# A change to a kernel

A Trainium2 kernel in Tile for eight cores. Each change is traced through the code before it is run; then its result is given, and at the end why.

## The inputs

From the reference program:

~~~python
D_MODEL = 1024
BATCH = 1
SEQ = 1024
DEPTH = 1
GRID_W = 64
CTX_LEN = 256
RET_HEADS = 8
RET_DK = 64
RET_DV = 64
RET_W = RET_HEADS * RET_DK
RET_VW = RET_HEADS * RET_DV
RET_CHUNK = 128
NA_HEADS = 8
NA_DH = 64
NA_W = NA_HEADS * NA_DH
NA_WIN_H = 8
NA_WIN_W = 16
D_FF = 4 * D_MODEL
ROPE_BASE = 10000.0
EPS = 1e-6
NEG_INF = -1e30
IN_COLS = 2 * RET_W + 2 * RET_VW + 3 * NA_W + 2 * D_MODEL
SPLIT_AT = (RET_W, 2 * RET_W, 2 * RET_W + RET_VW, 2 * RET_W + 2 * RET_VW,
            2 * RET_W + 2 * RET_VW + NA_W, 2 * RET_W + 2 * RET_VW + 2 * NA_W,
            2 * RET_W + 2 * RET_VW + 3 * NA_W)
kernel_name = 'hybrid_retention_natten_dit_block'
_drawn_inputs = setup_float32
def setup_float32(seed: int = 0) -> dict:
    key = jax.random.key(0)
    ks = jax.random.split(key, 18)
    def nrm(k, shape, s):
        return jax.random.normal(k, shape, jnp.float32) * s
    base_logit = jnp.asarray(np.log(2.0 ** (5 + np.arange(RET_HEADS)) - 1.0), jnp.float32)
    return {
        'x': nrm(ks[0], (BATCH, SEQ, D_MODEL), 1.0),
        'c': nrm(ks[1], (BATCH, D_MODEL), 1.0),
        'ctx': nrm(ks[2], (BATCH, CTX_LEN, D_MODEL), 1.0),
        'c_ctx': nrm(ks[3], (D_MODEL,), 1.0),
        'w_ada': nrm(ks[4], (DEPTH, D_MODEL, 6 * D_MODEL), 0.5 * D_MODEL ** -0.5),
        'b_ada': nrm(ks[5], (DEPTH, 6 * D_MODEL), 0.02),
        'norm_pre_mix': 1.0 + nrm(ks[6], (DEPTH, D_MODEL), 0.02),
        'norm_post_mix': 1.0 + nrm(ks[7], (DEPTH, D_MODEL), 0.02),
        'norm_pre_ffn': 1.0 + nrm(ks[8], (DEPTH, D_MODEL), 0.02),
        'norm_post_ffn': 1.0 + nrm(ks[9], (DEPTH, D_MODEL), 0.02),
        'w_in': nrm(ks[10], (DEPTH, D_MODEL, IN_COLS), D_MODEL ** -0.5),
        'ret_decay_logit': base_logit[None, None, :] + nrm(ks[11], (DEPTH, 2, RET_HEADS), 0.05),
        'w_ret_out': nrm(ks[12], (DEPTH, RET_VW, D_MODEL), RET_VW ** -0.5),
        'na_rpb': nrm(ks[13], (DEPTH, NA_HEADS, 2 * NA_WIN_H - 1, 2 * NA_WIN_W - 1), 0.02),
        'w_na_out': nrm(ks[14], (DEPTH, NA_W, D_MODEL), NA_W ** -0.5),
        'w_o': nrm(ks[15], (DEPTH, D_MODEL, D_MODEL), D_MODEL ** -0.5),
        'w_ff1': nrm(ks[16], (DEPTH, D_MODEL, D_FF), D_MODEL ** -0.5),
        'w_ff2': nrm(ks[17], (DEPTH, D_FF, D_MODEL), D_FF ** -0.5),
    }
def setup_float32(seed=0):
    import zlib
    import numpy as np
    out = dict(_drawn_inputs(seed))
    spreads = {}
    factors = {'norm_pre_mix': 4.958,
     'norm_post_mix': 22.74,
     'norm_pre_ffn': 30.889,
     'norm_post_ffn': 32.518,
     'na_rpb': 30.199}
    for name, (base, spread) in spreads.items():
        noise = np.random.default_rng([zlib.crc32(name.encode()), seed]).standard_normal(out[name].shape)
        drawn = base * np.exp(spread * noise) if base else spread * noise
        out[name] = __import__('jax').numpy.asarray(drawn.astype(out[name].dtype))
    for name, factor in factors.items():
        out[name] = (out[name] * factor).astype(out[name].dtype)
    return out
def setup_inputs():
    return {k: jnp.asarray(v).astype(jnp.bfloat16) for k, v in setup_float32(0).items()}
~~~

## The kernel

This version passes the check below. Parts that the changes do not touch are left out, as marked.

~~~python
import numpy as np
import ml_dtypes
import concourse.bass as bass
from concourse import mybir
from concourse.libnrt import PhysicalAddress, get_dma_mask_from_physical, logical_to_physical_core_id
BF = mybir.dt.bfloat16
F32 = mybir.dt.float32
ACTF = mybir.ActivationFunctionType
ALU = mybir.AluOpType
AX = mybir.AxisListType
GROUPS = [list(range(8))]
P = 128
BIG = 1e30
OFF = {
    "rbs": 51200,
    "ycat": 57856,
# ... lines 17 to 24 left out
    "wc": 31744,
    "w1_4": 32768,
    "wgf": 36864,
    "nbi": 40960,
    "w1_5": 40960,
    "nbe0": 42752,
    "nbe1": 44288,
    "nbe6": 45824,
    "nbe7": 47360,
# ... lines 34 to 42 stand in the diff
    "rt": 57856,
    "nb": 59904,
    "v1": 61952,
# ... lines 46 to 51 stand in the diff
    "x1": 67584,
    "kst": 67584,
    "x2": 69632,
    "tk": 16384,
    "x3": 71680,
    "x4": 73728,
    "w2_01": 73728,
    "qk": 74752,
    "x5": 75776,
    "kw": 77824,
    "x6": 77824,
    "qT": 79872,
    "x7": 79872,
    "qfb": 81920,
    "c0": 81920,
    "w2_02": 81920,
    "kT": 83968,
    "c1": 83968,
    "wada1": 86016,
    "gs": 86016,
    "wada2": 90112,
    "w2_03": 90112,
    "w2_10": 98304,
    "xT": 98304,
    "w2_11": 106496,
    "w2_12": 114688,
    "w7": 114688,
    "wg": 122880,
    "w2_13": 122880,
    "xcT": 126976,
# ... lines 82 to 102 left out
def _tables():
# ... lines 104 to 106 left out
    row = (tok // 64).astype(np.float32)
# ... lines 108 to 117 left out
    jr = np.stack([127 - idx, idx], 1).astype(np.float32)
    cr = np.stack([255 - idx, idx, 127 - idx, idx + 128], 1).astype(np.float32)
# ... lines 120 to 123 left out
    cm = np.where(ok, 0.0, BIG).astype(np.float32)
    cf = np.concatenate([A, B, E, jr, cr, cm], 1).astype(np.float32)
    return np.eye(P).astype(ml_dtypes.bfloat16), cb, cf, sel
def kernel(tc, ins, outs):
# ... lines 128 to 137 left out
    w_ada = ins["w_ada"][0].rearrange("(k p) f -> p k f", p=P)
    out = outs[0][0]
    pid = nc.sync.partition_id()
    sync_dep = mybir.DependencyInfo(mybir.DependencyClass.Sync, mybir.DependencyReason.DATA)
    def after(dma, inst):
        tc.add_manual_dep(dma.ins, inst.ins.name, sync_dep, reason="pace")
# ... lines 144 to 150 left out
    ):
        def T(name, shape, dt):
            return mp.tile(shape, dt, name=name, offset=OFF[name])
        def big():
            return pp.tile([P, 1024], F32, name="big", tag="big")
        def mm():
            return pp.tile([P, 512], F32, name="mm", tag="mm")
        def tp():
            return pp.tile([P, 8, P], BF, name="tp", tag="tp")
        def flat(ap):
            return ap.rearrange("p a b -> p (a b)")
        cb = p.tile([P, cb_np.shape[1]], BF, name="cb")
        cf = p.tile([P, cf_np.shape[1]], F32, name="cf")
        identt = p.tile([P, P], BF, name="ident")
        ident = identt[:]
        cosd = cb[:, 0:512].rearrange("p (t h) -> p t h", h=64)
        sind = cb[:, 512:1024].rearrange("p (t h) -> p t h", h=64)
        tA, tB, tE = cf[:, 0:128], cf[:, 128:256], cf[:, 256:384]
        jr, cr, cm = cf[:, 384:386], cf[:, 386:390], cf[:, 390:454]
        ag1 = p.tile([P, 8, 4], F32, name="ag1")
        m2 = p.tile([P, 8, 4], F32, name="m2")
        G = p.tile([P, 8, 256], BF, name="G")
        yT = p.tile([P, 8, P], BF, name="yT")
        cc_cm = tc.collective(replica_groups=GROUPS, shared_outs=[ag1[:], m2[:], G[:], yT[:]], sems=4)
        cc = cc_cm.__enter__()
        def send(i, dst, src, **kw):
            return cc.remote_dma_broadcast_einops(dst, src, remote_sem=cc.sems[i], **kw)
# ... lines 178 to 180 left out
        v1b = T("v1b", [24, P], BF)
        lg = p.tile([P, 2], BF, name="lg")
        rp = T("rp", [16, P], BF)
        ones = p.tile([P, P], BF, name="ones")
        nc.gpsimd.memset(ones[:], 1.0)
        nc.gpsimd.memset(rp[:], 0.0)
        neghalf = p.tile([P, 8], F32, name="neghalf")
        nc.gpsimd.memset(neghalf[:], -0.5)
        nc.sync.dma_start(out=v1[0:8, :], in_=ins["c"][0].rearrange("(k p) -> k p", p=P))
        nc.scalar.dma_start(out=identt[:], in_=id_d[:])
        nc.sync.dma_start(out=v1[8:16, :], in_=ins["c_ctx"].rearrange("(k p) -> k p", p=P))
        xt = []
        def loadx(i, eng=nc.sync):
            t = T(f"x{i}" if i < 8 else f"c{i - 8}", [P, 1024], BF)
            eng.dma_start(out=t[:], in_=x[i * P:(i + 1) * P, :] if i < 8 else ins["ctx"][0][(i - 8) * P:(i - 7) * P, :])
            xt.append(t)
        loadx(0, nc.scalar)
# ... lines 198 to 213 stand in the diff
        loadw(6, 3)
        def spin(n, w=512):
            d = big()
            for _ in range(n):
                nc.tensor.matmul(d[:, 0:w], lhsT=ones[:], rhs=ones[:].unsqueeze(1).to_broadcast([P, w // P, P]), start=True, stop=True)
        ssx = p.tile([P, 10], F32, name="ssx")
        rsx = p.tile([P, 10], F32, name="rsx")
        xT = T("xT", [P, 8, 1024], BF)
        xcT = T("xcT", [P, 8, 256], BF)
        def xprep(i):
            pt = tp()
            for b in range(8):
                nc.tensor.transpose(pt[:, b, :], xt[i][:, b * P:(b + 1) * P], ident)
            nc.vector.tensor_copy(xT[:, :, i * P:(i + 1) * P] if i < 8 else xcT[:, :, (i - 8) * P:(i - 7) * P], pt[:])
        def stats(i):
            sq = wk.tile([P, 1024], BF, name="sq", tag="sq")
            nc.scalar.activation(out=sq[:], in_=xt[i][:], func=ACTF.Square, scale=1.0 / 32, accum_out=ssx[:, i:i + 1])
            nc.gpsimd.tensor_scalar(out=rsx[:, i:i + 1], in0=ssx[:, i:i + 1], scalar1=1e-6, scalar2=None, op0=ALU.add)
            nc.gpsimd.tensor_tensor(out=rsx[:, i:i + 1], in0=rsx[:, i:i + 1], in1=neghalf[:, 0:1], op=ALU.pow)
        warm = p.tile([P, 1], F32, name="warm")
        nc.scalar.activation(out=warm[:], in_=ones[:, 0:1], func=ACTF.Tanh)
        spin(4)
        pv = tp()
        nc.tensor.transpose(pv[:, 0, 0:16], v1[:], ident[0:16, 0:16])
# ... lines 238 to 240 left out
        nc.scalar.activation(out=th[:], in_=vc[:, 0:16], func=ACTF.Tanh, scale=0.5)
        nc.vector.tensor_scalar(out=th[:], in0=th[:], scalar1=0.5, scalar2=0.5, op0=ALU.mult, op1=ALU.add)
        sil = p.tile([P, 16], F32, name="sil")
        nc.vector.tensor_tensor(out=sil[:], in0=th[:], in1=vc[:, 0:16], op=ALU.mult)
        sl = p.tile([P, 4, 8], BF, name="sl")
        silv = sil[:].rearrange("p (l k) -> p l k", l=2)
        nc.vector.tensor_copy(sl[:, 0:2, :], silv)
        nc.vector.tensor_tensor(out=sl[:, 2:4, :], in0=silv, in1=sl[:, 0:2, :], op=ALU.subtract)
        xprep(0)
        lf = p.tile([P, 2], F32, name="lf")
        ax = p.tile([P, 2], F32, name="ax")
        u = p.tile([P, 2], F32, name="u")
        nc.scalar.activation(out=ax[:], in_=lg[:], func=ACTF.Abs)
        nc.scalar.activation(out=u[:], in_=ax[:], func=ACTF.Exp, scale=-1.0)
        nc.vector.tensor_scalar(out=u[:], in0=u[:], scalar1=1.0, scalar2=None, op0=ALU.add)
        nc.scalar.activation(out=ax[:], in_=u[:], func=ACTF.Ln)
        nc.vector.tensor_scalar(out=lf[:], in0=lg[:], scalar1=0.0, scalar2=None, op0=ALU.min)
        nc.scalar.activation(out=warm[:], in_=ones[:, 0:1], func=ACTF.Tanh)
        pa = mm()
        for j in range(2):
            for k in range(8):
                nc.tensor.matmul(pa[:, 4 * j:4 * j + 4], lhsT=wada1[:, k, j * P:(j + 1) * P], rhs=sl[:, :, k], start=(k == 0), stop=(k == 7))
# ... lines 263 to 266 left out
        am_ = nc.vector.tensor_tensor(out=am[:], in0=pav[:, :, 0:2], in1=pav[:, :, 2:4], op=ALU.add)
        n_ = send(0, ag1[:], flat(am[:]), repeat="R p c -> S p R c")
        recv(0, n_, ag1[:])
        xprep(1)
        pv = tp()
        nc.tensor.transpose(pv[:, 0, 0:24], v1b[:], ident[0:24, 0:24])
        nc.vector.tensor_copy(vc[:, 16:40], pv[:, 0, 0:24])
        spin(2)
# ... lines 275 to 281 stand in the diff
        dmask = p.tile([P, P], BF, name="dmask")
        qdec = p.tile([P, P], BF, name="qdec")
        g128 = p.tile([P, 1], F32, name="g128")
        kd = p.tile([P, 6], F32, name="kd")
        kde = p.tile([P, 6], F32, name="kde")
        nc.vector.memset(ln8[:], float(-np.log(8.0)))
        nc.vector.tensor_tensor(out=lf[:], in0=lf[:], in1=ax[:], op=ALU.subtract)
        nc.vector.tensor_copy(lv[0:64, :], lf[0:64, 0:1])
        nc.vector.tensor_copy(lv[64:128, :], lf[64:128, 1:2])
        for i in range(4, 6):
            loadx(i)
        loadw(0, 4)
        loadw(1, 5)
        nc.sync.dma_start(out=cb[:], in_=cb_d[:])
        for i in range(6, 10):
            loadx(i)
        sel = T("D", [20, 10, P], BF)
# ... lines 299 to 317 stand in the diff
        w2 = {}
        pace = []
        def paced(dma):
            if len(pace) > 1:
                after(dma, pace[-2])
            pace.append(dma)
            return dma
# ... lines 325 to 327 left out
        def loadw2(n, q):
            w2[n, q] = T(f"w2_{n}{q}", [P, 8, 512], BF)
            return paced(nc.sync.dma_start(out=w2[n, q][:], in_=w2v[:, q * 8:q * 8 + 8, n * 512:(n + 1) * 512]))
        wm = T("wm", [P, 8, 1024], BF)
        paced(nc.sync.dma_start(out=wm[0:64], in_=ins["w_ret_out"][0].rearrange("(h p) f -> p h f", p=64)))
        paced(nc.sync.dma_start(out=wm[64:128], in_=ins["w_na_out"][0].rearrange("(h p) f -> p h f", p=64)))
        wo = T("wo", [P, 8, 1024], BF)
        wov = ins["w_o"][0].rearrange("(k p) f -> p k f", p=P)
        for i in range(2):
            paced(nc.sync.dma_start(out=wo[:, 4 * i:4 * i + 4, :], in_=wov[:, 4 * i:4 * i + 4, :]))
        xown = p.tile([P, 1024], BF, name="xown")
        nc.sync.dma_start(out=xown[:], in_=x[bass.ds(pid * P, P), :])
        for i in range(2):
            loadw1(i)
        tk = T("tk", [P, 8, 5, 64], BF)
        wf = T("wf", [P, 8, 7, 64], BF)
        wc = T("wc", [P, 8, 5, 64], BF)
        wgf = T("wgf", [P, 8, 256], BF)
        bb = p.tile([P, 320], BF, name="bb")
        def tokproj(t):
            ps = mm()
            for k in range(8):
                nc.tensor.matmul(ps[:, 0:320], lhsT=xT[:, k, t * P:(t + 1) * P], rhs=flat(wf[:, k, 2:7, :]), start=(k == 0), stop=(k == 7))
            nc.vector.scalar_tensor_tensor(out=flat(tk[:, t]), in0=ps[:, 0:320], scalar=rsx[:, t:t + 1], in1=bb[:], op0=ALU.mult, op1=ALU.add)
# ... lines 352 to 354 left out
        sg = p.tile([P, 8, 64], BF, name="sg")
        tg = wk.tile([P, 8, 64], BF, name="tg", tag="gp")
        qk = T("qk", [P, 8, 3, 64], BF)
        kw = T("kw", [P, 8, 2, 64], BF)
        def rope(hf):
            s = slice(hf * 4, hf * 4 + 4)
            sw = wk.tile([P, 4, 2, 64], BF, name="sw", tag="sw")
            for h0, h1 in ((0, 32), (32, 0)):
                nc.vector.tensor_tensor(out=sw[:, :, :, h0:h0 + 32], in0=tk[:, s, 0:4:3, h1:h1 + 32],
                                        in1=sind[:, s, h0:h0 + 32].unsqueeze(2).to_broadcast([P, 4, 2, 32]), op=ALU.mult)
            nc.vector.tensor_tensor(out=qk[:, s, 0:2], in0=tk[:, s, 0:4:3, :], in1=cosd[:, s].unsqueeze(2).to_broadcast([P, 4, 2, 64]), op=ALU.mult)
            nc.vector.tensor_tensor(out=qk[:, s, 0:2], in0=qk[:, s, 0:2], in1=sw[:], op=ALU.add)
            nc.scalar.copy(out=qk[:, s, 2], in_=qk[:, s, 1])
        def qkproj(n):
            w = 512 if n < 2 else 256
            ps = mm()
            for k in range(8):
                nc.tensor.matmul(ps[:, 0:w], lhsT=flat((wf if n < 2 else wc)[:, k, 0:2, :]),
                                 rhs=xT[:, k, n * 512:(n + 1) * 512] if n < 2 else xcT[:, k, :], start=(k == 0), stop=(k == 7))
            tt = wk.tile([P, 512], F32, name="tt", tag="sb")
            nc.vector.tensor_tensor(out=tt[:, 0:w], in0=ps[:, 0:w], in1=rbs[:, n * 512:n * 512 + w], op=ALU.mult)
            kd_ = kst[:, n * 512:(n + 1) * 512] if n < 2 else kcst[:]
            l = n // 2
            nc.scalar.activation(out=kd_[64:128], in_=tt[64:128, 0:w], func=ACTF.Identity, bias=bt[64:128, l:l + 1])
            if n < 2:
                s = slice(n * 512, (n + 1) * 512)
                nc.scalar.activation(out=qst[0:64, s], in_=tt[0:64, :], func=ACTF.Identity, scale=-0.125, bias=bq[:, 0:1])
                nc.gpsimd.tensor_copy(qst[64:128, s], qst[0:64, s])
            nc.vector.scalar_tensor_tensor(out=kd_[0:64], in0=tt[64:128, 0:w], scalar=bt[64:128, l:l + 1], in1=kd_[64:128], op0=ALU.add, op1=ALU.subtract)
# ... lines 384 to 386 left out
        def row_rstd():
            nc.vector.tensor_copy(rhl[:, 0, :], rsx[:])
            nc.vector.tensor_tensor(out=rhl[:, 1, :], in0=rsx[:], in1=rhl[:, 0, :], op=ALU.subtract)
            prs = tp()
            nc.tensor.transpose(prs[0:20, 0, :], flat(rhl[:]), ident)
            nc.vector.tensor_copy(rsT[:], prs[0:20, 0, :])
        def row_bcast():
            rb = [big(), big()]
            for t in range(10):
                nc.tensor.matmul(rb[t // 8][:, t % 8 * P:(t % 8 + 1) * P], lhsT=sel[:, t, :], rhs=rsT[:], start=True, stop=True)
            nc.scalar.copy(out=rbs[:, 0:1024], in_=rb[0][:])
            nc.scalar.copy(out=rbs[:, 1024:1280], in_=rb[1][:, 0:256])
        m1 = p.tile([P, 2, 16], F32, name="m1")
        amul = p.tile([P, 2, 8], F32, name="amul")
        shb = p.tile([P, 2, 8], BF, name="shb")
        nc.vector.tensor_tensor(out=m1[:].rearrange("p l g -> p g l"), in0=ag1[:].rearrange("p r (j l) -> p (r j) l", l=2),
# ... lines 403 to 442 stand in the diff
        bt = p.tile([P, 2], F32, name="bt")
        nc.vector.tensor_copy(bt[:], pbt[:, 0:2])
# ... lines 445 to 518 stand in the diff
            k0 = P * (0 if t < 2 else (4 if t >= 6 else t - 2))
            nl = 512 if edge else 640
            w = nl + 256
            q_ = qst[:, t * P:(t + 1) * P]
            S = big()
            nc.tensor.matmul(S[:, 0:512], lhsT=q_, rhs=kst[:, k0:k0 + 512], start=True, stop=True)
            if not edge:
                nc.tensor.matmul(S[:, 512:640], lhsT=q_, rhs=kst[:, k0 + 512:k0 + 640], start=True, stop=True)
            nc.tensor.matmul(S[:, nl:w], lhsT=q_, rhs=kcst[:], start=True, stop=True)
            sb = wk.tile([P, 896], F32, name="sb", tag="sb")
            mn = wk.tile([P, 1], F32, name="mn", tag="mn", bufs=4)
            nc.vector.tensor_tensor_reduce(out=sb[:, 0:w], in0=S[:, 0:w], in1=flat(nbias[t][:])[:, 0:w],
                                           scale=1.0, scalar=3e38, op0=ALU.add, op1=ALU.min, accum_out=mn[:])
            pr = wk.tile([P, 896], BF, name="pr", tag="pr")
            sm = wk.tile([P, 1], F32, name="sm", tag="sm", bufs=4)
            nc.scalar.activation(out=pr[:, 0:w], in_=sb[:, 0:w], func=ACTF.Exp, scale=-1.0, bias=mn[:, 0:1], accum_out=sm[:])
            nap[t] = (pr, sm, w // P, k0 // P)
        def na_transpose(t):
            pr, sm, nblk, base = nap[t]
            pt = tp()
            for j in range(nblk):
                nc.tensor.transpose(pt[:, j, :], pr[:, j * P:(j + 1) * P], ident)
            prT = wk.tile([P, 7, P], BF, name="prT", tag="prT")
            if t % 2 == 0:
# ... lines 543 to 558 stand in the diff
        GT = [p.tile([P, 1024], BF, name=f"gt{j}") for j in range(2)]
        dg = []
        def second_modulation():
            nc.vector.scalar_tensor_tensor(out=amul2[:], in0=m2f[:, 16:24], scalar=1.0, in1=gv[:, 8:16], op0=ALU.add, op1=ALU.mult)
            nc.vector.tensor_tensor(out=gg[:, 0, :], in0=m2f[:, 0:8], in1=gv[:, 0:8], op=ALU.mult)
            nc.vector.tensor_tensor(out=gg[:, 1, :], in0=m2f[:, 24:32], in1=gv[:, 16:24], op=ALU.mult)
# ... lines 565 to 666 stand in the diff
        cc_cm.__exit__(None, None, None)
        after(loadw1(2), y_)
        for i in range(3, 8):
            loadw1(i)
        for n, q in ((0, 0), (0, 1), (0, 2), (0, 3), (1, 0), (1, 1)):
# ... lines 672 to 677 stand in the diff
        yps = [mm(), mm()]
        def merge(q):
            s = slice(q * 256, (q + 1) * 256)
            pR = tp2()
            pN2 = tp2()
            for h in range(8):
                nc.tensor.matmul(pR[:, 0:256], lhsT=yT[0:64, h, :], rhs=wm[0:64, h, s], start=(h == 0), stop=(h == 7))
                nc.tensor.matmul(pN2[:, 0:256], lhsT=yT[64:128, h, :], rhs=wm[64:128, h, s], start=(h == 0), stop=(h == 7))
            ma = wk.tile([P, 256], BF, name="ma", tag="pr")
            nc.vector.scalar_tensor_tensor(out=ma[:], in0=Gf[:, s], scalar=1.0, in1=pR[:, 0:256], op0=ALU.add, op1=ALU.mult)
            mb = wk.tile([P, 256], BF, name="mb", tag="prT")
            nc.vector.scalar_tensor_tensor(out=mb[:], in0=Gf[:, 1024 + q * 256:1024 + (q + 1) * 256], scalar=1.0, in1=pN2[:, 0:256], op0=ALU.add, op1=ALU.mult)
            nc.vector.tensor_tensor(out=mt[:, s], in0=ma[:], in1=mb[:], op=ALU.add)
        def merge_t(q):
            pt = tp()
            for b in range(2):
                nc.tensor.transpose(pt[:, b, :], mt[:, (q * 2 + b) * P:(q * 2 + b + 1) * P], ident)
            nc.scalar.mul(mT[:, q * 2:q * 2 + 2, :], pt[:, 0:2, :], 0.5)
        def merge_o(q, ns=(0, 1)):
            for k in range(2 * q, 2 * q + 2):
                for n in ns:
                    s = slice(n * 512, (n + 1) * 512)
# ... lines 700 to 764 left out
        for q in range(8):
            ps = mm()
# ... lines 767 to 792 left out
        with tc.collective(replica_groups=GROUPS, shared_outs=[every[:]], sems=2) as cc:
# ... lines 794 to 796 left out
            for arm in tc.SwitchCoreId([mybir.EngineType.Pool], n=128):
                rank = arm.logical % 8
                base = arm.logical - rank
                home = logical_to_physical_core_id(base, arm.node_id_4)
                if rank:
                    to = PhysicalAddress.from_phys(home)
                    for n in range(2):
                        cc.remote_dma(every[:, n, rank - 1], fin[:, n], remote_sem=cc.sems[n], pid=to.pnc, routing_id=to.rid,
# ... lines 805 to 812 left out
~~~

## The check

Each version is built for the chip and then run in the instruction-level simulator with its race detector on. The run must end, and the outputs must be finite and agree with the reference within bounds. A version can fail by a data race, a semaphore race, a deadlock, NaN or inf, wrong values, a read of memory that it has not written, or a refusal by the build. The simulator fills memory that was never written with NaN and refuses most reads of bytes that still belong to an earlier tile. Tile gives a tile its slot at its first write; tiles of one tag take their slots in the order in which the code first writes them, while other ready work may be reordered; a deadlock over slots is found when the kernel is built.

## Change 1, to the kernel above

~~~diff
--- before.py
+++ after.py
@@ -34,9 +34,7 @@
     "At": 49152,
     "w1_6": 49152,
     "osq": 51200,
-    "qq": 51200,
     "on": 53248,
-    "R": 54272,
     "Rb": 56320,
     "ckw": 57344,
     "w1_7": 57344,
@@ -46,6 +44,10 @@
     "v2": 62208,
     "rp": 62464,
     "v1b": 62720,
+    "gtab": 62976,
+    "ysb": 74752,
+    "msk": 121856,
+    "dgi": 69632,
     "x0": 65536,
     "w2_00": 65536,
     "qst": 65536,
@@ -198,16 +200,16 @@
         loadx(1, nc.scalar)
         wada1 = T("wada1", [P, 8, 256], BF)
         nc.sync.dma_start(out=wada1[:], in_=w_ada[:, :, bass.ds(pid * 256, 256)])
-        nc.scalar.dma_start(out=lg[:], in_=ins["ret_decay_logit"].rearrange("a b c -> a (b c)").partition_broadcast(P).rearrange("p a b -> p (a b)"))
-        nc.scalar.dma_start(out=v1b[0:8, :], in_=ins["norm_pre_mix"][0].rearrange("(k p) -> k p", p=P))
-        nc.scalar.dma_start(out=v1b[8:24, :], in_=ins["b_ada"][0][0:2048].rearrange("(k p) -> k p", p=P))
-        nc.scalar.dma_start(out=rp[1:16, 48:79], in_=ins["na_rpb"][0, 0])
+        nc.sync.dma_start(out=lg[:], in_=ins["ret_decay_logit"].rearrange("a b c -> a (b c)").partition_broadcast(P).rearrange("p a b -> p (a b)"))
+        nc.sync.dma_start(out=v1b[0:8, :], in_=ins["norm_pre_mix"][0].rearrange("(k p) -> k p", p=P))
+        nc.sync.dma_start(out=v1b[8:24, :], in_=ins["b_ada"][0][0:2048].rearrange("(k p) -> k p", p=P))
         w7 = T("w7", [P, 8, 7, 64], BF)
         def loadw(slot, s):
             return nc.sync.dma_start(out=w7[:, :, slot, :], in_=w_in4[:, :, s, bass.ds(pid * 64, 64)])
         for i in range(2, 4):
             loadx(i)
         loadw(2, 1)
+        nc.sync.dma_start(out=rp[1:16, 48:79], in_=ins["na_rpb"][0, 0])
         loadw(3, 2)
         loadw(4, 6)
         loadw(5, 0)
@@ -275,7 +277,7 @@
         xprep(2)
         spin(2)
         xprep(3)
-        spin(8)
+        spin(3)
         lv = p.tile([P, 1], F32, name="lv")
         ln8 = p.tile([P, 1], F32, name="ln8")
         tmp = p.tile([P, P], F32, name="mtmp")
@@ -299,19 +301,19 @@
         nc.sync.dma_start(out=flat(sel[:]), in_=sel_d[:])
         nc.sync.dma_start(out=cf[:], in_=cf_d[:])
         nc.sync.dma_start(out=pad_d[:], in_=rp[:].unsqueeze(1).to_broadcast([16, 64, P]))
+        rt = T("rt", [P, 15, 64], BF)
         wg = T("wg", [P, 8, 256], BF)
         nc.sync.dma_start(out=wg[:], in_=w_in[:, :, bass.ds(pid * 256 + 3584, 256)])
         v2 = T("v2", [28, P], BF)
         nc.sync.dma_start(out=v2[24:28, :], in_=ins["b_ada"][0][bass.ds(pid * 512 + 2048, 512)].rearrange("(k p) -> k p", p=P))
         for j, nm in enumerate(("norm_post_mix", "norm_pre_ffn", "norm_post_ffn")):
             nc.sync.dma_start(out=v2[8 * j:8 * j + 8, :], in_=ins[nm][0].rearrange("(k p) -> k p", p=P))
-        wada2 = T("wada2", [P, 8, 512], BF)
-        nc.sync.dma_start(out=wada2[:], in_=w_ada[:, :, bass.ds(pid * 512 + 2048, 512)])
-        rt = T("rt", [P, 15, 64], BF)
         pda = pad_d[:]
         for rr in range(2):
             src = bass.AP(pda.tensor, pda.offset + (1 - rr) * 8192 + 63, [[127, 64], [8192, 15], [1, 64]])
             nc.sync.dma_start(out=rt[rr * 64:(rr + 1) * 64, :, :], in_=src)
+        wada2 = T("wada2", [P, 8, 512], BF)
+        nc.sync.dma_start(out=wada2[:], in_=w_ada[:, :, bass.ds(pid * 512 + 2048, 512)])
         w1v = ins["w_ff1"][0].rearrange("(k p) f -> p k f", p=P)
         w2v = ins["w_ff2"][0].rearrange("(k p) f -> p k f", p=P)
         w1 = {}
@@ -403,40 +405,67 @@
                                 in1=vc[:, 24:40].unsqueeze(2).to_broadcast([P, 16, 2]), op=ALU.add)
         nc.vector.scalar_tensor_tensor(out=amul[:], in0=m1[:, :, 8:16], scalar=1.0, in1=vc[:, 16:24].unsqueeze(1).to_broadcast([P, 2, 8]), op0=ALU.add, op1=ALU.mult)
         nc.vector.tensor_copy(shb[:], m1[:, :, 0:8])
+        msk = T("msk", [P, 512], BF)
+        nc.gpsimd.memset(msk[:], 1.0)
+        nc.gpsimd.memset(msk[:].rearrange("p (e s) -> p e s", s=8)[:, :, 0], 0.0)
         for k in range(8):
             nc.vector.tensor_scalar(out=wf[:, k, 2:7, :], in0=w7[:, k, 2:7, :], scalar1=amul[:, 0, k:k + 1], scalar2=None, op0=ALU.mult)
-        pb = mm()
+        def bias_row(w, l, n):
+            ps = mm()
+            for k in range(8):
+                nc.tensor.matmul(ps[:, 0:n], lhsT=shb[:, l, k:k + 1].to_broadcast([P, P]), rhs=w(k), start=(k == 0), stop=(k == 7))
+            return ps
+        pb = bias_row(lambda k: flat(w7[:, k, 2:7, :]), 0, 320)
+        for i in range(3):
+            stats(i)
+        nc.scalar.copy(out=bb[:], in_=pb[:, 0:320])
+        for i in range(3, 10):
+            stats(i)
         for k in range(8):
-            nc.tensor.matmul(pb[:, 0:320], lhsT=shb[:, 0, k:k + 1].to_broadcast([P, P]), rhs=flat(w7[:, k, 2:7, :]), start=(k == 0), stop=(k == 7))
-        stats(0)
-        stats(1)
-        nc.scalar.copy(out=bb[:], in_=pb[:, 0:320])
-        for i in range(2, 10):
-            stats(i)
+            nc.scalar.mul(wc[:, k], w7[:, k, 0:5, :], amul[:, 1, k:k + 1])
+        nb = T("nb", [P, 15, 64], BF)
+        nbias = {}
+        def edge_table(t, e0):
+            te = T(f"nbe{t}", [P, 12, 64], BF)
+            nc.gpsimd.tensor_copy(te[:, 0:8, :], nb[:, e0:e0 + 8, :])
+            nc.gpsimd.memset(te[:, 8:12, :], 0.0)
+            nbias[t] = te
+        ti = T("nbi", [P, 14, 64], BF)
+        for t in (2, 3, 4, 5):
+            nbias[t] = ti
+        gtab = T("gtab", [P, 512], F32)
+        def decays():
+            nc.vector.tensor_tensor(out=kd[:, 0:2], in0=jr, in1=lf[:], op=ALU.mult)
+            nc.vector.tensor_tensor(out=kd[:, 2:6].rearrange("p (a b) -> p a b", b=2), in0=cr.rearrange("p (a b) -> p a b", b=2),
+                                    in1=lf[:].unsqueeze(1).to_broadcast([P, 2, 2]), op=ALU.mult)
+            nc.scalar.activation(out=kde[:], in_=kd[:], func=ACTF.Exp, bias=ln8[:, 0:1])
+            nc.vector.tensor_scalar(out=tmp[:], in0=tA, scalar1=lf[:, 0:1], scalar2=None, op0=ALU.mult)
+            nc.vector.scalar_tensor_tensor(out=tmp[:], in0=tB, scalar=lf[:, 1:2], in1=tmp[:], op0=ALU.mult, op1=ALU.add)
+            nc.scalar.activation(out=dmask[:], in_=tmp[:], func=ACTF.Exp, bias=ln8[:, 0:1])
+            nc.scalar.activation(out=qdec[:], in_=tE, func=ACTF.Exp, scale=lv[:, 0:1])
+            nc.scalar.activation(out=g128[:], in_=lv[:], func=ACTF.Exp, scale=128.0)
+            nc.scalar.mul(gtab[:], msk[:], g128[:, 0:1])
         tokproj(0)
         tokproj(1)
         for t in range(4, 10):
             xprep(t)
-            tokproj(t - 2)
+            if t < 9:
+                tokproj(t - 2)
             if 4 <= t < 8:
                 for k in range(2 * t - 8, 2 * t - 6):
                     nc.vector.tensor_scalar(out=wf[:, k, 0:2, :], in0=w7[:, k, 0:2, :], scalar1=amul[:, 0, k:k + 1], scalar2=None, op0=ALU.mult)
-                    nc.vector.tensor_scalar(out=wc[:, k], in0=w7[:, k, 0:5, :], scalar1=amul[:, 1, k:k + 1], scalar2=None, op0=ALU.mult)
             if t == 6:
                 rope(0)
             if t == 8:
                 row_rstd()
-            if t == 9:
-                row_bcast()
-        nc.vector.tensor_tensor(out=kd[:, 0:2], in0=jr, in1=lf[:], op=ALU.mult)
-        nc.vector.tensor_tensor(out=kd[:, 2:6].rearrange("p (a b) -> p a b", b=2), in0=cr.rearrange("p (a b) -> p a b", b=2),
-                                in1=lf[:].unsqueeze(1).to_broadcast([P, 2, 2]), op=ALU.mult)
-        nc.scalar.activation(out=kde[:], in_=kd[:], func=ACTF.Exp, bias=ln8[:, 0:1])
-        nc.vector.tensor_scalar(out=tmp[:], in0=tA, scalar1=lf[:, 0:1], scalar2=None, op0=ALU.mult)
-        nc.vector.scalar_tensor_tensor(out=tmp[:], in0=tB, scalar=lf[:, 1:2], in1=tmp[:], op0=ALU.mult, op1=ALU.add)
-        nc.scalar.activation(out=dmask[:], in_=tmp[:], func=ACTF.Exp, bias=ln8[:, 0:1])
-        nc.scalar.activation(out=qdec[:], in_=tE, func=ACTF.Exp, scale=lv[:, 0:1])
-        nc.scalar.activation(out=g128[:], in_=lv[:], func=ACTF.Exp, scale=128.0)
+                nc.vector.scalar_tensor_tensor(out=nb[:], in0=rt[:], scalar=-1.0, in1=cm.unsqueeze(1).to_broadcast([P, 15, 64]), op0=ALU.mult, op1=ALU.add)
+        edge_table(0, 7)
+        edge_table(1, 5)
+        row_bcast()
+        tokproj(7)
+        decays()
+        for k in range(8):
+            nc.scalar.mul(wgf[:, k, :], wg[:, k, :], amul[:, 0, k:k + 1])
         pbt = mm()
         for k in range(8):
             nc.tensor.matmul(pbt[:, 0:2], lhsT=flat(w7[:, k, 0:2, :]), rhs=shb[:, :, k], start=(k == 0), stop=(k == 7))
@@ -445,74 +474,35 @@
         bq = p.tile([64, 1], F32, name="bq")
         nc.vector.tensor_scalar(out=bq[:], in0=bt[0:64, 0:1], scalar1=-0.125, scalar2=None, op0=ALU.mult)
         rope(1)
+        qkproj(2)
         qkproj(0)
-        qkproj(1)
         for j in range(2):
             nc.vector.tensor_scalar(out=kw[:, :, j, :], in0=qk[:, :, 0, :], scalar1=kde[:, j:j + 1], scalar2=None, op0=ALU.mult)
-        pbc = mm()
-        for k in range(8):
-            nc.tensor.matmul(pbc[:, 0:192], lhsT=shb[:, 1, k:k + 1].to_broadcast([P, P]), rhs=flat(w7[:, k, 2:5, :]), start=(k == 0), stop=(k == 7))
+        pbc = bias_row(lambda k: flat(w7[:, k, 2:5, :]), 1, 192)
         bbc = p.tile([P, 192], BF, name="bbc")
         nc.scalar.copy(out=bbc[:], in_=pbc[:, 0:192])
-        qkproj(2)
-        for k in range(8):
-            nc.vector.tensor_scalar(out=wgf[:, k, :], in0=wg[:, k, :], scalar1=amul[:, 0, k:k + 1], scalar2=None, op0=ALU.mult)
-        nc.scalar.activation(out=tg[:], in_=tk[:, :, 4, :], func=ACTF.Tanh, scale=0.5)
-        nc.gpsimd.tensor_scalar(out=tg[:], in0=tg[:], scalar1=1.0, scalar2=None, op0=ALU.add)
-        nb = T("nb", [P, 15, 64], BF)
-        nc.vector.scalar_tensor_tensor(out=nb[:], in0=rt[:], scalar=-1.0, in1=cm.unsqueeze(1).to_broadcast([P, 15, 64]), op0=ALU.mult, op1=ALU.add)
-        nbias = {}
-        def edge_table(t, e0):
-            te = T(f"nbe{t}", [P, 12, 64], BF)
-            nc.gpsimd.tensor_copy(te[:, 0:8, :], nb[:, e0:e0 + 8, :])
-            nc.gpsimd.memset(te[:, 8:12, :], 0.0)
-            nbias[t] = te
-        edge_table(0, 7)
-        edge_table(1, 5)
-        ti = T("nbi", [P, 14, 64], BF)
+        rsxh = p.tile([P, 8], F32, name="rsxh")
+        rinv = p.tile([P, 8], F32, name="rinv")
+        dgi = T("dgi", [P, 8, P], BF)
+        nc.vector.tensor_scalar(out=rsxh[:], in0=rsx[:, 0:8], scalar1=0.5, scalar2=None, op0=ALU.mult)
+        nc.vector.scalar_tensor_tensor(out=rinv[:], in0=ssx[:, 0:8], scalar=1e-6, in1=rsx[:, 0:8], op0=ALU.add, op1=ALU.mult)
+        qkproj(1)
         nc.gpsimd.tensor_copy(ti[:, 0:10, :], nb[:, 3:13, :])
         nc.gpsimd.memset(ti[:, 10:14, :], 0.0)
         nc.gpsimd.memset(ti[0:64, 8:10, :], BIG)
         nc.gpsimd.memset(ti[64:128, 0, :], BIG)
         nc.gpsimd.memset(ti[64:128, 9, :], BIG)
-        for t in (2, 3, 4, 5):
-            nbias[t] = ti
-        ck = p.tile([P, 2, 3, 64], BF, name="ck")
-        for t in range(2):
-            ps = mm()
-            for k in range(8):
-                nc.tensor.matmul(ps[:, 0:192], lhsT=xcT[:, k, t * P:(t + 1) * P], rhs=flat(wc[:, k, 2:5, :]), start=(k == 0), stop=(k == 7))
-            nc.vector.scalar_tensor_tensor(out=flat(ck[:, t]), in0=ps[:, 0:192], scalar=rsx[:, 8 + t:9 + t], in1=bbc[:], op0=ALU.mult, op1=ALU.add)
-        pbg = mm()
-        for k in range(8):
-            nc.tensor.matmul(pbg[:, 0:256], lhsT=shb[:, 0, k:k + 1].to_broadcast([P, P]), rhs=wg[:, k, :], start=(k == 0), stop=(k == 7))
-        bbg = p.tile([P, 256], BF, name="bbg")
-        nc.scalar.copy(out=bbg[:], in_=pbg[:, 0:256])
-        nc.gpsimd.tensor_tensor(out=sg[:], in0=tg[:], in1=tk[:, :, 4, :], op=ALU.mult)
-        pv2 = tp()
-        nc.tensor.transpose(pv2[:, 0, 0:28], v2[:], ident[0:28, 0:28])
-        gv = p.tile([P, 28], F32, name="gv")
-        nc.vector.tensor_copy(gv[:], pv2[:, 0, 0:28])
-        pa2 = mm()
-        for j in range(4):
-            for k in range(8):
-                nc.tensor.matmul(pa2[:, 2 * j:2 * j + 2], lhsT=wada2[:, k, j * P:(j + 1) * P], rhs=sl[:, 0:4:2, k], start=(k == 0), stop=(k == 7))
-        am2 = p.tile([P, 4], F32, name="am2")
-        pa2v = pa2[:, 0:8].rearrange("p (j l) -> p j l", l=2)
-        nc.vector.tensor_tensor(out=am2[:], in0=pa2v[:, :, 0], in1=gv[:, 24:28], op=ALU.add)
-        nc.vector.tensor_tensor(out=am2[:], in0=am2[:], in1=pa2v[:, :, 1], op=ALU.add)
-        nM = send(1, m2[:], am2[:], repeat="R p c -> S p R c")
-        loadw2(1, 2)
-        loadw2(1, 3)
+        for t in range(8):
+            nc.gpsimd.tensor_scalar(out=dgi[:, t, :], in0=ident, scalar1=rinv[:, t:t + 1], scalar2=None, op0=ALU.mult)
         ycat = T("ycat", [P, 8, P], BF)
         gs = T("gs", [P, 8, 256], BF)
+        bbg = p.tile([P, 256], BF, name="bbg")
         def gates(t):
             ps = mm()
+            nc.tensor.matmul(ps[:, 0:256], lhsT=dgi[:, t, :], rhs=bbg[:], start=True, stop=False)
             for k in range(8):
-                nc.tensor.matmul(ps[:, 0:256], lhsT=xT[:, k, t * P:(t + 1) * P], rhs=wgf[:, k, :], start=(k == 0), stop=(k == 7))
-            gp = wk.tile([P, 256], BF, name="gp", tag="sw")
-            nc.vector.scalar_tensor_tensor(out=gp[:], in0=ps[:, 0:256], scalar=rsx[:, t:t + 1], in1=bbg[:], op0=ALU.mult, op1=ALU.add)
-            nc.scalar.activation(out=gs[:, t, :], in_=gp[:], func=ACTF.Tanh, scale=0.5)
+                nc.tensor.matmul(ps[:, 0:256], lhsT=xT[:, k, t * P:(t + 1) * P], rhs=wgf[:, k, :], start=False, stop=(k == 7))
+            return nc.scalar.activation(out=gs[:, t, :], in_=ps[:, 0:256], func=ACTF.Tanh, scale=rsxh[:, t:t + 1])
         nap = {}
         def na_scores(t):
             edge = t in (0, 1, 6, 7)
@@ -543,16 +533,71 @@
                 nc.vector.tensor_copy(prT[:, 0:nblk, :], pt[:, 0:nblk, :])
             else:
                 nc.scalar.copy(out=prT[:, 0:nblk, :], in_=pt[:, 0:nblk, :])
-            nap[t] += (prT,)
-        def na_values(t):
-            pr, sm, nblk, base, prT = nap[t]
             rc = wk.tile([P, 1], F32, name="rc", tag="rc", bufs=4)
             nc.vector.reciprocal(out=rc[:], in_=sm[:])
+            nap[t] += (prT, rc)
+        def na_values(t):
+            pr, sm, nblk, base, prT, rc = nap[t]
             on_ = mm()
             for j in range(nblk):
                 vv = tk[:, base + j, 2, :] if j < nblk - 2 else ck[:, j - nblk + 2, 2, :]
                 nc.tensor.matmul(on_[:, 0:64], lhsT=prT[:, j, :], rhs=vv, start=(j == 0), stop=(j == nblk - 1))
             nc.vector.tensor_scalar(out=ycat[:, t, 64:128], in0=on_[:, 0:64], scalar1=rc[:, 0:1], scalar2=None, op0=ALU.mult)
+        na_scores(0)
+        na_scores(1)
+        ck = p.tile([P, 2, 3, 64], BF, name="ck")
+        for t in range(2):
+            ps = mm()
+            for k in range(8):
+                nc.tensor.matmul(ps[:, 0:192], lhsT=xcT[:, k, t * P:(t + 1) * P], rhs=flat(wc[:, k, 2:5, :]), start=(k == 0), stop=(k == 7))
+            nc.vector.scalar_tensor_tensor(out=flat(ck[:, t]), in0=ps[:, 0:192], scalar=rsx[:, 8 + t:9 + t], in1=bbc[:], op0=ALU.mult, op1=ALU.add)
+        ckw = T("ckw", [P, 2, 2, 64], BF)
+        nc.vector.tensor_tensor(out=ckw[:], in0=ck[:, :, 0, :].unsqueeze(2).to_broadcast([P, 2, 2, 64]),
+                                in1=kde[:, 2:6].rearrange("p (t j) -> p t j", j=2).unsqueeze(3).to_broadcast([P, 2, 2, 64]), op=ALU.mult)
+        qT = T("qT", [64, 8, P], BF)
+        qfb = T("qfb", [P, 8, P], BF)
+        kT = T("kT", [64, 8, P], BF)
+        pk = tp()
+        for c in range(8):
+            nc.tensor.transpose(pk[0:64, c, :], qk[:, c, 0, :], ident)
+        nc.scalar.copy(out=kT[:], in_=pk[0:64])
+        pq = tp()
+        for c in range(8):
+            nc.tensor.transpose(pq[:, c, :], flat(qk[:, c, 1:3, :]), ident)
+        nc.scalar.copy(out=qT[:], in_=pq[0:64])
+        nc.vector.tensor_tensor(out=qfb[:], in0=pq[:], in1=qdec[:].unsqueeze(1).to_broadcast([P, 8, P]), op=ALU.mult)
+        pbg = bias_row(lambda k: wg[:, k, :], 0, 256)
+        nc.scalar.copy(out=bbg[:], in_=pbg[:, 0:256])
+        pss = mm()
+        pse = pss[:].rearrange("p (e s) -> p s e", s=8)
+        for t in range(2):
+            nc.tensor.matmul(pse[:, 0, :], lhsT=flat(ckw[:, t]), rhs=ck[:, t, 1, :], start=(t == 0), stop=(t == 1))
+        for c in range(7):
+            nc.tensor.matmul(pse[0:64, c + 1, :], lhsT=kw[:, c, 0, :], rhs=tk[:, c, 1, :], start=True, stop=True)
+            nc.tensor.matmul(pse[64:128, c + 1, :], lhsT=kw[:, 7 - c, 1, :], rhs=tk[:, 7 - c, 1, :], start=True, stop=True)
+        Rb = T("Rb", [P, 512], BF)
+        nc.vector.tensor_tensor_scan(out=Rb[:], data0=gtab[:], data1=pss[:], initial=0.0, op0=ALU.mult, op1=ALU.add)
+        Rs = Rb[:].rearrange("p (e s) -> p s e", s=8)
+        pv2 = tp()
+        nc.tensor.transpose(pv2[:, 0, 0:28], v2[:], ident[0:28, 0:28])
+        gv = p.tile([P, 28], F32, name="gv")
+        nc.vector.tensor_copy(gv[:], pv2[:, 0, 0:28])
+        pa2 = mm()
+        for j in range(4):
+            for k in range(8):
+                nc.tensor.matmul(pa2[:, 2 * j:2 * j + 2], lhsT=wada2[:, k, j * P:(j + 1) * P], rhs=sl[:, 0:4:2, k], start=(k == 0), stop=(k == 7))
+        am2 = p.tile([P, 4], F32, name="am2")
+        pa2v = pa2[:, 0:8].rearrange("p (j l) -> p j l", l=2)
+        nc.vector.tensor_tensor(out=am2[:], in0=pa2v[:, :, 0], in1=gv[:, 24:28], op=ALU.add)
+        nc.vector.tensor_tensor(out=am2[:], in0=am2[:], in1=pa2v[:, :, 1], op=ALU.add)
+        nM = send(1, m2[:], am2[:], repeat="R p c -> S p R c")
+        loadw2(1, 2)
+        loadw2(1, 3)
+        edge_table(6, 3)
+        edge_table(7, 1)
+        nc.scalar.activation(out=tg[:], in_=tk[:, :, 4, :], func=ACTF.Tanh, scale=0.5)
+        nc.gpsimd.tensor_scalar(out=tg[:], in0=tg[:], scalar1=1.0, scalar2=None, op0=ALU.add)
+        nc.gpsimd.tensor_tensor(out=sg[:], in0=tg[:], in1=tk[:, :, 4, :], op=ALU.mult)
         m2f = m2[:].rearrange("p r j -> p (r j)")
         amul2 = p.tile([P, 8], F32, name="amul2")
         gg = p.tile([P, 2, 8], F32, name="gg")
@@ -565,102 +610,65 @@
         def gate_diag(j):
             dg.append(wk.tile([P, 8, P], BF, name="dg", tag="sq"))
             for b in range(8):
-                nc.vector.tensor_scalar(out=dg[j][:, b, :], in0=ident, scalar1=gg[:, j, b:b + 1], scalar2=None, op0=ALU.mult)
+                nc.gpsimd.tensor_scalar(out=dg[j][:, b, :], in0=ident, scalar1=gg[:, j, b:b + 1], scalar2=None, op0=ALU.mult)
         def gate_rows(j):
             for n in range(2):
                 ps = mm()
                 nc.tensor.matmul(ps[:], lhsT=ones[:], rhs=flat(dg[j][:, 4 * n:4 * n + 4, :]), start=True, stop=True)
                 nc.scalar.copy(out=GT[j][:, n * 512:(n + 1) * 512], in_=ps[:])
-        qT = T("qT", [64, 8, P], BF)
-        qfb = T("qfb", [P, 8, P], BF)
-        kT = T("kT", [64, 8, P], BF)
-        ckw = T("ckw", [P, 2, 2, 64], BF)
-        for t in range(2):
-            for j in range(2):
-                nc.vector.tensor_scalar(out=ckw[:, t, j, :], in0=ck[:, t, 0, :], scalar1=kde[:, 2 + 2 * t + j:3 + 2 * t + j], scalar2=None, op0=ALU.mult)
-        pk = tp()
-        for c in range(8):
-            nc.tensor.transpose(pk[0:64, c, :], qk[:, c, 0, :], ident)
-        nc.scalar.copy(out=kT[:], in_=pk[0:64])
-        pq = tp()
-        for c in range(8):
-            nc.tensor.transpose(pq[:, c, :], flat(qk[:, c, 1:3, :]), ident)
-        nc.scalar.copy(out=qT[:], in_=pq[0:64])
-        na_scores(0)
-        pst = mm()
-        for t in range(2):
-            nc.tensor.matmul(pst[:, 0:64], lhsT=flat(ckw[:, t]), rhs=ck[:, t, 1, :], start=(t == 0), stop=(t == 1))
-        R = T("R", [P, 8, 64], F32)
-        nc.vector.tensor_copy(R[:, 0, :], pst[:, 0:64])
-        pss = mm()
-        for c in range(8):
-            nc.tensor.matmul(pss[0:64, c * 64:(c + 1) * 64], lhsT=kw[:, c, 0, :], rhs=tk[:, c, 1, :], start=True, stop=True)
-            nc.tensor.matmul(pss[64:128, c * 64:(c + 1) * 64], lhsT=kw[:, 7 - c, 1, :], rhs=tk[:, 7 - c, 1, :], start=True, stop=True)
-        na_scores(1)
-        nc.vector.tensor_tensor(out=qfb[:], in0=pq[:], in1=qdec[:].unsqueeze(1).to_broadcast([P, 8, P]), op=ALU.mult)
-        for c in range(1, 8):
-            nc.vector.scalar_tensor_tensor(out=R[:, c, :], in0=R[:, c - 1, :], scalar=g128[:, 0:1], in1=pss[:, (c - 1) * 64:c * 64], op0=ALU.mult, op1=ALU.add)
-        Rb = T("Rb", [P, 8, 64], BF)
-        nc.scalar.copy(out=Rb[0:64], in_=R[0:64])
-        nc.scalar.copy(out=Rb[64:128], in_=R[64:128, ::-1, :])
         At = T("At", [P, 8, P], BF)
-        for h in range(2):
+        osq = T("osq", [P, 8, 64], F32)
+        on = T("on", [P, 8, 64], BF)
+        ors = p.tile([P, 8], F32, name="ors")
+        oss = p.tile([P, 8], F32, name="oss")
+        def ret_scores(h):
             pA = mm()
             for c in range(4):
                 nc.tensor.matmul(pA[:, c * P:(c + 1) * P], lhsT=kT[:, 4 * h + c, :], rhs=qT[:, 4 * h + c, :], start=True, stop=True)
             nc.vector.tensor_tensor(out=At[:, 4 * h:4 * h + 4], in0=pA[:].rearrange("p (c i) -> p c i", i=P), in1=dmask[:].unsqueeze(1).to_broadcast([P, 4, P]), op=ALU.mult)
-        na_transpose(0)
-        gates(0)
-        na_scores(2)
-        na_values(0)
-        po = mm()
-        for c in range(8):
-            nc.tensor.matmul(po[:, c * 64:(c + 1) * 64], lhsT=At[:, c, :], rhs=tk[:, c, 1, :], start=True, stop=False)
-            nc.tensor.matmul(po[:, c * 64:(c + 1) * 64], lhsT=qfb[:, c, :], rhs=Rb[:, c, :], start=False, stop=True)
-        osq = T("osq", [P, 8, 64], F32)
-        nc.scalar.activation(out=osq[:], in_=po[:].rearrange("p (c e) -> p c e", e=64), func=ACTF.Square, scale=0.25)
-        on = T("on", [P, 8, 64], BF)
-        ors = p.tile([P, 8], F32, name="ors")
-        oss = p.tile([P, 8], F32, name="oss")
-        nc.vector.tensor_copy(on[:], po[:].rearrange("p (c e) -> p c e", e=64))
-        nc.gpsimd.tensor_tensor(out=sg[:], in0=sg[:], in1=on[:], op=ALU.mult)
-        for t in range(1, 8):
+        def ret_values():
+            po = mm()
+            for c in range(8):
+                o = po[:, c * 64:(c + 1) * 64]
+                nc.tensor.matmul(o, lhsT=At[:, c, :], rhs=tk[:, c, 1, :], start=True, stop=False)
+                nc.tensor.matmul(o, lhsT=qfb[0:64, c, :], rhs=Rs[0:64, c, :], start=False, stop=False)
+                nc.tensor.matmul(o, lhsT=qfb[64:128, c, :], rhs=Rs[64:128, 7 - c, :], start=False, stop=True)
+            pov = po[:].rearrange("p (c e) -> p c e", e=64)
+            nc.scalar.activation(out=osq[:], in_=pov, func=ACTF.Square, scale=0.25)
+            nc.vector.tensor_tensor(out=on[:], in0=pov, in1=sg[:], op=ALU.mult)
+        ysb = T("ysb", [P, 8, P], BF)
+        for t in range(8):
             na_transpose(t)
             if t < 6:
                 na_scores(t + 2)
-            if t == 1:
+            if t < 2:
+                ret_scores(t)
+            if t == 2:
+                ret_values()
+            if t == 3:
                 nc.vector.tensor_reduce(out=oss[:], in_=osq[:], axis=AX.X, op=ALU.add)
                 nc.gpsimd.tensor_scalar(out=ors[:], in0=oss[:], scalar1=4e-6, scalar2=None, op0=ALU.add)
                 nc.gpsimd.tensor_tensor(out=ors[:], in0=ors[:], in1=neghalf[:], op=ALU.pow)
-                edge_table(6, 3)
-                edge_table(7, 1)
+                nc.gpsimd.tensor_tensor(out=ycat[:, :, 0:64], in0=on[:], in1=ors[:].unsqueeze(2).to_broadcast([P, 8, 64]), op=ALU.mult)
                 recv(1, nM, m2[:])
-            if t == 3:
-                nc.vector.tensor_tensor(out=ycat[:, :, 0:64], in0=sg[:], in1=ors[:].unsqueeze(2).to_broadcast([P, 8, 64]), op=ALU.mult)
-            if t < 7:
-                gates(t)
-            else:
+            if t == 4:
+                second_modulation()
+                gate_diag(0)
+                gate_diag(1)
+            if t >= 1:
+                gates(t - 1)
+            if t == 7:
                 py = tp()
                 for c in range(6):
                     nc.tensor.transpose(py[:, c, :], ycat[:, c, :], ident)
                 nc.vector.tensor_copy(ysb[:, 0:6], py[:, 0:6])
-                gates(7)
-            if t == 4:
-                second_modulation()
-            if t in (5, 6):
-                gate_diag(t - 5)
-            if t == 6:
-                ysb = wk.tile([P, 8, P], BF, name="ysb", tag="sb")
             na_values(t)
-        ssxo = p.tile([P, 1], F32, name="ssxo")
-        sq = wk.tile([P, 1024], BF, name="sq", tag="sq")
-        nc.scalar.activation(out=sq[:], in_=xown[:], func=ACTF.Square, scale=1.0 / 32, accum_out=ssxo[:])
-        nc.vector.tensor_scalar(out=ssxo[:], in0=ssxo[:], scalar1=1e-6, scalar2=None, op0=ALU.add)
         py2 = tp()
         for t in range(6, 8):
             nc.tensor.transpose(py2[:, t, :], ycat[:, t, :], ident)
-        y_ = nc.vector.tensor_copy(ysb[:, 6:8], py2[:, 6:8])
+        nc.vector.tensor_copy(ysb[:, 6:8], py2[:, 6:8])
         nY = send(3, yT[:], ysb[:], rearrange="R p S c -> S p R c")
+        y_ = gates(7)
         nG = send(2, G[:], gs[:], rearrange="R p S c -> S p R c")
         recv(3, nY, yT[:])
         recv(2, nG, G[:])
@@ -672,6 +680,10 @@
             loadw2(n, q)
         gate_rows(0)
         gate_rows(1)
+        ssxo = p.tile([P, 1], F32, name="ssxo")
+        sq = wk.tile([P, 1024], BF, name="sq", tag="sq")
+        nc.scalar.activation(out=sq[:], in_=xown[:], func=ACTF.Square, scale=1.0 / 32, accum_out=ssxo[:])
+        nc.vector.tensor_scalar(out=ssxo[:], in0=ssxo[:], scalar1=1e-6, scalar2=None, op0=ALU.add)
         Gf = flat(G[:])
         mt = wk.tile([P, 1024], BF, name="mt", tag="sq")
         mT = wk.tile([P, 8, P], BF, name="mT", tag="sq")
~~~

### Trace

1. Hunks in order.
 - OFF: drops "qq" and "R"; adds "gtab" 62976, "ysb" 74752, "msk" 121856, "dgi" 69632.
 - Loads: four move from the scalar to the sync queue, and the `rp` load moves later. `spin(8)` becomes `spin(3)`. The `rt` loads go before `wada2`.
 - Projection part: `msk`, `bias_row`, `wc` on ScalarE, `gtab`, `decays`, and `nb` and the edge tables earlier.
 - Gates: the bias enters PSUM through `dgi` and `bbg`; `gp` goes.
 - Retention: `R` and its loop become `tensor_tensor_scan` over one `mm` bank `pss`, and `Rb` becomes [P, 512].
 - Output: `po` is built from three matmuls per chunk; `on` takes `sg`.
 - Tail: `rc` moves into `na_transpose`, `gate_diag` goes to GpSimd, `ysb` becomes a fixed tile, send 3 goes before `gates(7)`, and the `ssxo` block goes after `gate_rows`.

2. Do the new fixed offsets clash with live tiles?
 - `gtab` is 512 × 4 = 2048 B, 62976..65024. `v1b` ends at 62720 + 256 = 62976, and `x0` starts at 65536.
 - `msk` is 1024 B, 121856..122880. `w7` is 7168 B from 114688 and ends at 121856; `wg` starts at 122880.
 - `dgi` is 2048 B at 69632, the range of `x2`. The last readers of `x2`, `xprep(2)` and `stats(2)`, are written earlier; `kst` ends at 69632.
 - `ysb` is 74752..76800, over `qk` (74752..77824). The last read of `qk` is the `pq` transposes, before the loop.
 - `w2_01` covers `ysb` but is loaded after the collective exits.
 - Some OFF lines are left out, so the printed neighbours are all that can be checked. Among these nothing clashes.

3. Are moved reads still written first?
 - `rp`: the memset is earlier, then the load, then the `pad_d` store, then `rt`.
 - `nb` at t = 8 reads `rt` and `cm`. `edge_table(0, 7)` and `edge_table(1, 5)` follow, then `na_scores(0)` and `na_scores(1)`.
 - `ti` is filled before `na_scores(2)`; tables 6 and 7 are filled before the loop.
 - `tokproj`: 0 and 1, then t = 4..8 gives 2..6, then `tokproj(7)`, so `rope(1)` sees tk 4..7. `rope(0)` at t = 6 needs tk 0..3, done at t = 5.
 - `qkproj(2)` needs `wc`, `rbs` and `bt`; all three come before it.
 - `ckw` reads `kde` from `decays()`. No gap appears here.

4. Is the gate arithmetic unchanged? `rinv = (ssx + 1e-6) * rsx`, and rsx is (ssx + 1e-6)^-0.5, so rinv = 1/rsx. The PSUM value is x·w + bbg/rsx, and `scale=rsxh` gives 0.5·(rsx·x·w + bbg), the former Tanh argument. The first matmul has `start=True`, the other eight `start=False`. `bbg` is copied before the first `gates` call, which is in the loop at t = 1. t = 1..7 gives gates 0..6, and `gates(7)` follows before `nG`. The values hold.

5. Does the scan reproduce the old recurrence?
 - `pss` is viewed as (e s) with s = 8. Column s = 0 gets the context state over t = 0, 1. c = 0..6 fills s = 1..7, partitions 0..63 from chunk c and 64..127 from chunk 7 − c. All 512 columns are written.
 - PSUM bits: the t = 0 start clears the bank's bits and t = 1 accumulates at once, before another start. Later starts are single-matmul groups, so cleared bits elsewhere do no harm.
 - `msk` is 0 at s = 0, so the state is reset at each e. Then R[1] = g·R[0] + kv[0], and the last is R[7] = g·R[6] + kv[6], as before.
 - The old backward half was stored reversed; the new read is `Rs[64:128, 7 - c, :]`, the same index.
 - Only `pss` is a PSUM input, so the one-PSUM-input limit is kept. The output is bf16; the Trainium skill does not say how a builder judges that, and VectorE computes in fp32.

6. Pool tags. In tag "sq", after the tiles of `stats`, the order is dg0, dg1, `sq`, `mt`, `mT`. `gate_rows(0)` and `gate_rows(1)` are written before `sq`, so with two slots `sq` waits for a reader already ahead of it. Tag "pr": `na_scores(0)` and `(1)`, then each `na_transpose(t)` precedes `na_scores(t + 2)`. `nap[t]` has four items at transpose and six at values, matching the unpacking. No cycle.

7. The new engine choices. `gate_diag` and `dgi` on GpSimd read SBUF only (`ident`, `gg`, `rinv`). The `ycat[:, :, 0:64]` multiply on GpSimd has SBUF inputs. `on` is now a VectorE op with one PSUM input, `pov`. Legal.

8. Now the three matmuls in `ret_values`, all into `o = po[:, c * 64:(c + 1) * 64]`:
 - `lhsT=At[:, c, :]`, K = 128, all row groups, `start=True`;
 - `lhsT=qfb[0:64, c, :], rhs=Rs[0:64, c, :]`, K = 64 from partition 0;
 - `lhsT=qfb[64:128, c, :], rhs=Rs[64:128, 7 - c, :]`, K = 64 from partition 64.
 Each has M = 128 and N = 64, so each writes the four quadrants of the one bank of `po`. For c = 0 the columns are 0..63, for c = 4 256..319, for c = 7 448..511; second and third always hit the same columns.

9. Can the second and third be in the array together? The TensorE page of the Trainium skill takes the row tile from the operands' start partition and says matmuls on distinct row groups run concurrently, starts about 4 ns apart. Rows 0..63 and 64..127 are distinct. The first matmul is issued before both, so it does not separate the second from the third, which are adjacent in issue order.

10. Does anything order these two writes? The PSUM page of the Trainium skill says different row tiles may not access one bank at the same time, that software must synchronise them, and that such a pair into one bank × quadrant raises a collision at four or more fp32 columns. Here N is 64. Tile gives two TensorE instructions queue order only, which does not suffice across row tiles. No semaphore or other engine's work stands between the two lines. The old code had one K = 128 matmul, `lhsT=qfb[:, c, :]` with `rhs=Rb[:, c, :]`, so the pair is new. In `merge`, the halves 0:64 and 64:128 go to separate tiles, `pR` and `pN2`.

11. Is the same pattern elsewhere in the change? The `pss` matmuls at partitions 0:64 and 64:128 have K = 128 and differ in column tile, writing different quadrants; that is allowed. `ret_scores` uses only rows 0..63. `gates` has K = 128 throughout. Only `po` is affected.

12. Weighing. Arithmetic, offsets, write-before-read and slots close. What remains is the row-tile pair in `po`, adjacent for every c, with nothing ordering the bank accesses. The smaller risk is a builder objection to the bf16 scan output, which no printed line supports. The forecast is a reported PSUM bank conflict in `ret_values`, first at c = 0.

Verdict before the run: it fails with a data race (chance of passing: 14 in 100).

### Result

The version failed with a data race.

~~~text
concourse.bass_interp.WorkerRaceCondition: Worker process crashed during simulation: 1 (exit code 1), 2 (exit code 1), 3 (exit code 1), 4 (exit code 1), 5 (exit code 1), 6 (exit code 1), 7 (exit code 1), 8 (exit code 1)
Worker 1 raised bass_rust.PsumBankConflict: PSUM bank conflict (core 0): PE WRITE(mm_966) and the earlier PE WRITE(mm_966) both use PSUM bank 6, partitions 0-31, and nothing orders them: the earlier instruction is PE instruction #768 and engine PE is only synchronized with PE instructions through #744. PSUM collision: two Tensor Engine matmuls from different row tiles (stationary operands at SBUF partitions 0 and 64, tiling mode 64x128) write the same PSUM bank quadrant (partitions 0-127 and 0-127) without ordering. The PE array runs different row tiles of one tiling mode concurrently; on trn2 [cut]
Prior Instruction I-968 :  PE Matmult out=[dt.float32@mm_966_set:[[512, 128], [1, 64]]] in=[dt.bfloat16@Rb_797_set:[[512, 64], [8, 64]], dt.bfloat16@qfb_747_set:[[1024, 64], [1, 128]]] start_tensor_calc=False stop_tensor_calc=False tile_size=(64, 128) tile_position=(0, 0) ldweights=False  layer=timed_kernel
Current Instruction I-969 :  PE Matmult out=[dt.float32@mm_966_set:[[512, 128], [1, 64]]] in=[dt.bfloat16@Rb_797_set+32775:[[512, 64], [8, 64]], dt.bfloat16@qfb_747_set+65536:[[1024, 64], [1, 128]]] start_tensor_calc=False stop_tensor_calc=True tile_size=(64, 128) tile_position=(64, 0) ldweights=False  layer=timed_kernel
Prior Instruction Traceback:
File "kernel.py", line 647, in kernel
ret_values()
File "kernel.py", line 634, in ret_values
nc.tensor.matmul(o, lhsT=qfb[0:64, c, :], rhs=Rs[0:64, c, :], start=False, stop=False)
~~~

## Trying a fix

Steps 8 to 10 found this: I-968 reads `qfb[0:64, c, :]` at row 0, I-969 `qfb[64:128, c, :]` at row 64, both writing `mm_966`, bank 6. Each chunk needs one K = 128 matmul, so the backward states must again be stored in chunk order.

~~~diff
--- before.py
+++ after.py
@@ -36,4 +36,5 @@
     "osq": 51200,
     "on": 53248,
+    "R": 54272,
     "Rb": 56320,
     "ckw": 57344,
@@ -576,7 +577,10 @@
             nc.tensor.matmul(pse[0:64, c + 1, :], lhsT=kw[:, c, 0, :], rhs=tk[:, c, 1, :], start=True, stop=True)
             nc.tensor.matmul(pse[64:128, c + 1, :], lhsT=kw[:, 7 - c, 1, :], rhs=tk[:, 7 - c, 1, :], start=True, stop=True)
-        Rb = T("Rb", [P, 512], BF)
-        nc.vector.tensor_tensor_scan(out=Rb[:], data0=gtab[:], data1=pss[:], initial=0.0, op0=ALU.mult, op1=ALU.add)
-        Rs = Rb[:].rearrange("p (e s) -> p s e", s=8)
+        R = T("R", [P, 512], BF)
+        nc.vector.tensor_tensor_scan(out=R[:], data0=gtab[:], data1=pss[:], initial=0.0, op0=ALU.mult, op1=ALU.add)
+        Rs = R[:].rearrange("p (e s) -> p s e", s=8)
+        Rb = T("Rb", [P, 8, 64], BF)
+        nc.scalar.copy(out=Rb[0:64], in_=Rs[0:64])
+        nc.scalar.copy(out=Rb[64:128], in_=Rs[64:128, ::-1, :])
         pv2 = tp()
         nc.tensor.transpose(pv2[:, 0, 0:28], v2[:], ident[0:28, 0:28])
@@ -632,6 +636,5 @@
                 o = po[:, c * 64:(c + 1) * 64]
                 nc.tensor.matmul(o, lhsT=At[:, c, :], rhs=tk[:, c, 1, :], start=True, stop=False)
-                nc.tensor.matmul(o, lhsT=qfb[0:64, c, :], rhs=Rs[0:64, c, :], start=False, stop=False)
-                nc.tensor.matmul(o, lhsT=qfb[64:128, c, :], rhs=Rs[64:128, 7 - c, :], start=False, stop=True)
+                nc.tensor.matmul(o, lhsT=qfb[:, c, :], rhs=Rb[:, c, :], start=False, stop=True)
             pov = po[:].rearrange("p (c e) -> p c e", e=64)
             nc.scalar.activation(out=osq[:], in_=pov, func=ACTF.Square, scale=0.25)
~~~

All sixteen matmuls into `po` now use K = 128, so no two row tiles meet there. `Rb[64:128, c]` holds `Rs[64:128, 7 - c]`, the same product. `R` takes 1024 B at 54272, ending at 55296, inside its former range; `rbs` has its last printed reader, `qkproj(1)`, earlier. The reversed copy of a rearranged view is a small risk. The larger one is a later fault, since the run stopped at `ret_values`. Chance of passing: 80 in 100.

The patched version passed the check.

The run confirms that one K = 128 matmul per chunk for the two state products clears the conflict and that the reversed copy builds and gives right values; the patched version was not run on a chip. It cures the fault. It gives up reading the scan output directly: two ScalarE copies and the tile `R` return. "must again be stored in chunk order" is too strong, since separate PSUM tiles, as in `merge`, would also do. No other printed place needs mending.

## Why change 1 failed

The rule is in the message and in step 10: different row tiles of one tiling mode may not write one PSUM bank × quadrant at the same time, and software must order them. Before the change one matmul over all 128 rows added both directions, so no second row tile wrote `po`.

A chip would be exposed too: the PSUM page measured error 1004 for such pairs at four or more fp32 columns, and here there are 64. This kernel on a chip: not run.

The trace in hindsight. The forecast was right, and steps 8 to 10 decided it. The second rhs in the message is at `Rb_797_set+32775`, that is 64 × 512 + 7, so the pair is at c = 0, as step 12 forecast.

Step 2 could not check the left-out OFF lines, and step 6 assumed "With two slots" for a tag whose bufs are not printed. The patched version keeps the bf16 scan output, now in `R`, and passes, which settles the builder doubt of steps 5 and 12; its pass also bears out the gate and scan arithmetic of steps 4 and 5 in the simulator.

To carry over. When a full-height matmul is split into partition slices, check where each stationary slice starts: slices of one tiling mode in different row groups must not write one PSUM bank × quadrant without explicit ordering, even inside one accumulation group on one queue. Laying the data out so that one full-height matmul serves avoids the pair.
